# A change to a kernel

A Trainium2 kernel in raw Bass. Each change is traced through the code before it is run; then its result is given, and at the end why.

## The inputs

From the reference program:

~~~python
D_MODEL = 2048
BATCH = 1
SEQ = 256
DEPTH = 1
CHUNK = 64
Q_BLOCK = 128
D_MIX = D_MODEL
A_HEADS = 8
A_DK = 64
A_DV = 2 * A_DK
A_WIDTH = A_HEADS * A_DV
B_HEADS = 4
B_WIDTH = D_MIX - A_WIDTH
B_DV = B_WIDTH // B_HEADS
B_DK = B_DV // 2
GATE_RANK = 16
GATE_TAU = 16.0
N_BUCKETS = 32
MAX_DISTANCE = 256
N_GROUPS = 4
EXPERTS_PER_GROUP = 8
N_EXPERTS = N_GROUPS * EXPERTS_PER_GROUP
TOP_K = 2
D_EXPERT = D_MODEL // 4
MOE_BLOCK = 128
EPS = 1e-6
NEG_INF = -1e30
SZ_QA = A_HEADS * 2 * A_DK
SZ_KA = A_HEADS * 2 * A_DK
SZ_VA = A_WIDTH
SZ_QB = B_HEADS * B_DK
SZ_KB = B_HEADS * B_DK
SZ_VB = B_WIDTH
SZ_RB = B_WIDTH
SZ_ZB = GATE_RANK
D_IN = SZ_QA + SZ_KA + SZ_VA + SZ_QB + SZ_KB + SZ_VB + SZ_RB + SZ_ZB
kernel_name = "hybrid_diffattn_gla_hmoe_block"
_drawn_inputs = setup_inputs
def setup_inputs(seed: int = 0) -> dict:
    key = jax.random.key(seed)
    ks = jax.random.split(key, 26)
    f32 = jnp.float32
    nrm = lambda k, shape, s: jax.random.normal(k, shape, f32) * s
    gain = lambda k, shape: 1.0 + 0.05 * jax.random.normal(k, shape, f32)
    D, L = D_MODEL, DEPTH
    return {
        "x": nrm(ks[0], (BATCH, SEQ, D), 1.0),
        "c": nrm(ks[1], (BATCH, D), 1.0),
        "rel_bias": nrm(ks[2], (N_BUCKETS, A_HEADS), 0.5),
        "w_ada": nrm(ks[3], (L, D, 6 * D), 0.5 * D ** -0.5),
        "b_ada": nrm(ks[4], (L, 6 * D), 0.02),
        "g_pre_mix": gain(ks[5], (L, D)),
        "g_post_mix": gain(ks[6], (L, D)),
        "w_in": nrm(ks[7], (L, D, D_IN), D ** -0.5),
        "w_alpha": nrm(ks[8], (L, GATE_RANK, B_HEADS * B_DK), GATE_RANK ** -0.5),
        "b_alpha": nrm(ks[9], (L, B_HEADS * B_DK), 0.1),
        "lam_q1": nrm(ks[10], (L, A_DK), 0.1),
        "lam_k1": nrm(ks[11], (L, A_DK), 0.1),
        "lam_q2": nrm(ks[12], (L, A_DK), 0.1),
        "lam_k2": nrm(ks[13], (L, A_DK), 0.1),
        "g_sub_a": gain(ks[14], (L, A_DV)),
        "g_norm_b": gain(ks[15], (L, B_DV)),
        "w_out": nrm(ks[16], (L, D_MIX, D), D_MIX ** -0.5),
        "g_pre_ffn": gain(ks[17], (L, D)),
        "g_post_ffn": gain(ks[18], (L, D)),
        "w_router_g": nrm(ks[19], (L, D, N_GROUPS), D ** -0.5),
        "b_router_g": nrm(ks[20], (L, N_GROUPS), 0.01),
        "w_router_e": nrm(ks[21], (L, D, N_EXPERTS), D ** -0.5),
        "b_router_e": nrm(ks[22], (L, N_EXPERTS), 0.01),
        "w1": nrm(ks[23], (L, N_EXPERTS, D, D_EXPERT), D ** -0.5),
        "w3": nrm(ks[24], (L, N_EXPERTS, D, D_EXPERT), D ** -0.5),
        "w2": nrm(ks[25], (L, N_EXPERTS, D_EXPERT, D), D_EXPERT ** -0.5),
    }
def setup_inputs(seed=0):
    import zlib
    import numpy as np
    out = dict(_drawn_inputs(seed))
    spreads = {}
    factors = {'lam_q1': 4.51, 'g_post_ffn': 3.868, 'b_router_g': 8.0, 'b_router_e': 3.975}
    for name, (base, spread) in spreads.items():
        noise = np.random.default_rng([zlib.crc32(name.encode()), seed]).standard_normal(out[name].shape)
        drawn = base * np.exp(spread * noise) if base else spread * noise
        out[name] = __import__('jax').numpy.asarray(drawn.astype(out[name].dtype))
    for name, factor in factors.items():
        out[name] = (out[name] * factor).astype(out[name].dtype)
    return out
~~~

## The kernel

This version passes the check below. Parts that the changes do not touch are left out, as marked.

~~~python
import math
from contextlib import ExitStack
import numpy as np
import concourse.bass as bass
from concourse import mybir
D = 2048
S = 256
P = 128
TT = S // P
KD = D // P
CHUNK = 64
A_HEADS, A_DK, A_DV = 8, 64, 128
B_HEADS, B_DK, B_DV = 4, 128, 256
GATE_RANK, GATE_TAU = 16, 16.0
N_BUCKETS, MAX_DISTANCE = 32, 256
N_GROUPS, PER_GROUP = 4, 8
NE = N_GROUPS * PER_GROUP
# ... lines 18 to 22 left out
ROWS = 32
MAX_TILES = NE + (2 * S - NE) // ROWS + 1
UNIT = 8192
REL = 2 * S - 1
SKEW = 384
C_ID, C_LT, C_SUF, C_ONE, C_IOTA, C_THR, C_TOK, C_NH, C_HALF, C_BKT = 0, 128, 256, 384, 512, 544, 552, 554, 558, 560
C_KEEP = C_BKT
C_ALL = C_BKT + 512
ORDER = [0, 2, 4, 1, 3, 5, 7, 6, 8, 9, 10, 11]
# ... lines 32 to 37 stand in the diff
    return 4 * (g // 2) + i % 4, g % 2
def t5_bucket(rel):
    nb = N_BUCKETS // 2
    exact = nb // 2
# ... lines 42 to 87 left out
def build(nc, a, out):
    f32, i32, u32 = mybir.dt.float32, mybir.dt.int32, mybir.dt.uint32
    ALU, ACT, AX = mybir.AluOpType, mybir.ActivationFunctionType, mybir.AxisListType
# ... lines 91 to 94 left out
    with ctx:
        def sb(name, shape, dt=f32):
            return ctx.enter_context(nc.sbuf_tensor(name, shape, dt))
        def sem(name):
            return ctx.enter_context(nc.semaphore(name))
        def dram(name, shape, dt=f32):
            return nc.dram_tensor(name, shape, dt, kind="Internal")
        stream = sb("stream", [P, 5, UNIT])
        resid = sb("resid", [P, TT, D])
        acc = sb("acc", [P, D])
        wk = sb("wk", [P, 4096])
        cst = sb("cst", [P, C_KEEP])
        wr = sb("wr", [P, KD, N_GROUPS + NE])
        br = sb("br", [P, N_GROUPS + NE])
# ... lines 109 to 111 left out
        mod = sb("mod", [P, 6, KD])
# ... lines 113 to 115 left out
        st = sb("st", [P, 96])
        cums = sb("cums", [1, NE + 1], i32)
# ... lines 118 to 120 left out
        ident = cst[:, C_ID:C_ID + P]
        ones = cst[:, C_ONE:C_ONE + P]
        def view(t, lo, n, c):
            return t[:, lo:lo + n * c].rearrange("p (n c) -> p n c", n=n)
# ... lines 125 to 131 stand in the diff
        gl = resid[:, :, :].rearrange("p t d -> p (t d)")
        kdec, state = view(gl, 0, TT, 512), view(gl, 1024, B_HEADS, B_DV)
        la, tmp = view(gl, 2048, TT, 512), gl[:, 3072:4096]
        bias = view(wk, 0, A_HEADS, S)
        sc, pr = view(wk, 2048, 2, S), view(wk, 2560, 2, S)
        pd, pdT, on = wk[:, 3072:3328], wk[:, 3328:3584], view(wk, 3584, 4, A_DV)
        walpha, balpha, bkt = wk[0:GATE_RANK, 2048:2560], wk[:, 2560:3072], wk[0:N_BUCKETS, 3072:3584]
        zbT = wk[0:GATE_RANK, 3072:3328]
        wzb = view(s3, 7168, KD, GATE_RANK)
        relb, relrow, lamw = wk[0:N_BUCKETS, 3584:3592], wk[0:A_HEADS, 3600:3984], wk[:, 0:256]
        g1b = wk[:, 0:D]
        xe = view(wk, 2048, KD, ROWS)
        ab, eh, hid, ye = wk[:, 2560:2816], view(wk, 2816, 2, 64), view(wk, 2944, 2, 64), wk[:, 3072:3584]
# ... lines 145 to 155 stand in the diff
            v = wk[:, D + lo:D + lo + int(np.prod(shape))]
            if name in ("gi", "ei"):
                v = v.bitcast(u32)
            if len(shape) == 2:
                v = v.rearrange("p (a b) -> p a b", a=shape[0])
            if len(shape) == 3:
                v = v.rearrange("p (a b c) -> p a b c", a=shape[0], b=shape[1])
            return v
        def fin_rows(j):
            return stream[:, 0, D * j:D * j + D]
        ps = ctx.enter_context(nc.psum_tensor("ps", [P, 8, 512], f32))
        def bank(b, *dims):
            if not dims:
                return ps[:, b, :]
# ... lines 170 to 176 stand in the diff
        unit_in = [sem(f"unit_in{i}") for i in range(3)]
        ada_done = sem("ada_done")
        act_c, dve_c, pool_c = sem("act_chain"), sem("dve_chain"), sem("pool_chain")
        relrow_ps, relrow_sb, masked = sem("relrow_ps"), sem("relrow_sb"), sem("masked")
        c_exp = sem("c_exp")
        xsq, xr, xn = sem("xsq"), sem("xr"), sem("xn")
        xT_ps, xT_sb = sem("xT_ps"), sem("xT_sb")
        mod_ps, mod_sb = sem("mod_ps"), sem("mod_sb")
        hT_ready = sem("hT_ready")
        zb_ps, zb_sb, z_ps, z_abs, z_ln, la_sb = sem("zb_ps"), sem("zb_sb"), sem("z_ps"), sem("z_abs"), sem("z_ln"), sem("la_sb")
        suf_ps, suf_exp, kdec_sb = sem("suf_ps"), sem("suf_exp"), sem("kdec_sb")
        proj_ps, proj_sb = sem("proj_ps"), sem("proj_sb")
        s_ps, s_sb, p_max, p_exp, pd_sb = sem("s_ps"), sem("s_sb"), sem("p_max"), sem("p_exp"), sem("pd_sb")
        pdT_ps, pdT_sb, o_ps, o_sq, o_rs, o_sb = sem("pdT_ps"), sem("pdT_sb"), sem("o_ps"), sem("o_sq"), sem("o_rs"), sem("o_sb")
        oT_ps, oT_sb = sem("oT_ps"), sem("oT_sb")
        lam_sum, lam_exp = sem("lam_sum"), sem("lam_exp")
        kv_ps, state_sb, gla_ps = sem("kv_ps"), sem("state_sb"), sem("gla_ps")
# ... lines 194 to 203 stand in the diff
        w1_in, w3_in, w2_in = [sem("w1_in0"), sem("w1_in1")], [sem("w3_in0"), sem("w3_in1")], sem("w2_in")
# ... lines 205 to 212 stand in the diff
        w1 = a["w1"].rearrange("l e (p k) f -> (l e) p (k f)", p=P)
        w3 = a["w3"].rearrange("l e (p k) f -> (l e) p (k f)", p=P)
        w2 = a["w2"].rearrange("l e (k p) n -> (l e) p k n", p=P)
        x_d = a["x"].rearrange("b (t p) d -> (b p) t d", p=P)
        out_d = out.rearrange("b (t p) d -> (b p) t d", p=P)
        def row_bcast(ap, n):
            return bass.AP(tensor=ap.tensor, offset=ap.offset, ap=[[0, P], [1, n]])
# ... lines 220 to 245 left out
        def _(sp):
            def wait_used(item):
                if item[0] == "ada":
                    sp.wait_ge(ada_done, 4 * MODS.index(item[1]) + item[2] + 1)
                elif item[0] == "proj":
                    sp.wait_ge(proj_ps, 2 * item[1] + 2)
                else:
                    sp.wait_ge(proj_ps, 24 + 2 * item[1] + 2)
            for n, item in enumerate(STREAM):
# ... lines 255 to 258 left out
                if item[0] == "ada":
                    _, m, q = item
                    sp.dma_start(dst.rearrange("p (k n) -> p k n", k=4), w_ada[:, 4 * q:4 * q + 4, m, :]).then_inc(unit_in[s], 16)
                elif item[0] == "proj":
                    c = ORDER[item[1]]
                    sp.dma_start(dst.rearrange("p (k n) -> p k n", k=KD), w_in[:, :, 512 * c:512 * c + 512]).then_inc(unit_in[s], 16)
                else:
                    u = item[1]
                    sp.dma_start(dst.rearrange("p (k n) -> p k n", k=KD), w_out[:, :, 512 * u:512 * u + 512]).then_inc(unit_in[s], 16)
            for n in range(len(STREAM) - 3, len(STREAM)):
                wait_used(STREAM[n])
                if n % 3 == 0:
                    sp.dma_start(W1[0], w1[0]).then_inc(w1_in[0], 16)
                elif n % 3 == 1:
                    sp.dma_start(W1[1], w1[1]).then_inc(w1_in[1], 16)
# ... lines 274 to 287 stand in the diff
                    done = sp.value_load(cums[0:1, bass.ds(e - 1, 1)], min_val=1, max_val=MAX_TILES)
                    sp.wait_ge(ye_ps, done)
                    sp.dma_start(W1[b], w_unit(e, w1)).then_inc(w1_in[b], 16)
                    sp.dma_start(W3[b], w_unit(e, w3)).then_inc(w3_in[b], 16)
                    done = sp.value_load(cums[0:1, bass.ds(e, 1)], min_val=1, max_val=MAX_TILES)
# ... lines 293 to 302 stand in the diff
            pe.wait_ge(par_in, 16 * len(params))
            nc.tensor.matmul(bank(4)[0:A_HEADS, 0:384], relb, bkt[:, 0:384], start=True, stop=True).then_inc(relrow_ps, 1)
            for t in range(TT):
                pe.wait_ge(xn, t + 1)
# ... lines 307 to 313 left out
            for item in SCHED:
                kind = item[0]
                if kind == "mod":
# ... lines 317 to 320 left out
                    last.then_inc(mod_ps, 1)
# ... lines 322 to 395 left out
                elif kind == "gla":
                    n = item[1]
                    t, lo = n // 2, CHUNK * (n % 2)
                    if n == 0:
                        pe.wait_ge(kdec_sb, 1)
                        pe.wait_ge(mod_sb, MODS.index(4) + 1)
                        pe.wait_ge(oT_sb, 4)
                        pe.wait_ge(proj_sb, 24)
# ... lines 404 to 412 left out
                elif kind == "glanorm":
                    t = item[1]
                    pe.wait_ge(gla_sb, t + 1)
                    for j in range(2):
                        if t:
                            pe.wait_ge(glaT_sb, j + 1)
                        for k in range(4):
                            last = nc.tensor.transpose(bank(6 + j, 4, P)[:, k, :], rb[:, t, P * (4 * j + k):P * (4 * j + k) + P], ident)
                        last.then_inc(glaT_ps, 1)
                elif kind == "wout":
                    u = item[1]
                    s, n = SLOT[("wout", u)]
                    w = stream[:, s, :].rearrange("p (k n) -> p k n", k=KD)
# ... lines 426 to 431 stand in the diff
                            lhs = (oTa if k < 8 else oTb)[:, k % 8, P * t:P * t + P]
                            last = nc.tensor.matmul(bank(fill % 2), lhs, w[:, k, :], start=(k == 0), stop=(k == KD - 1))
# ... lines 434 to 451 stand in the diff
            lt = cst[:, C_LT:C_LT + P]
            nc.tensor.matmul(rk[:, 0, :], lt, R("M")[:, 0, :], start=True, stop=True)
            nc.tensor.matmul(rk[:, 1, :], ones, R("M")[:, 0, :], start=True, stop=False)
            nc.tensor.matmul(rk[:, 1, :], lt, R("M")[:, 1, :], start=False, stop=True)
            nc.tensor.matmul(rk[:, 2, :], ones, R("M")[:, 0, :], start=True, stop=False)
            nc.tensor.matmul(rk[:, 2, :], ones, R("M")[:, 1, :], start=False, stop=True).then_inc(rank_ps, 1)
# ... lines 458 to 470 stand in the diff
            turn_rows()
            pe.wait_ge(route_sb, 1)
            with pe.Fori(0, NE // 2) as i:
                for b in range(2):
                    lo = pe.value_load(cums[0:1, bass.ds(2 * i + b, 1)], min_val=0, max_val=MAX_TILES)
                    hi = pe.value_load(cums[0:1, bass.ds(2 * i + b + 1, 1)], min_val=1, max_val=MAX_TILES)
# ... lines 477 to 481 left out
                    with pe.Fori(lo, hi) as t:
# ... lines 483 to 488 left out
                        pe.wait_ge(pick_sb, t + 2)
# ... lines 490 to 494 left out
                        pe.wait_ge(rows_sb, t + 2)
# ... lines 496 to 505 left out
        def _(dve):
# ... lines 507 to 512 left out
            def link(ins):
                step(ins)
                settle()
# ... lines 516 to 520 left out
            def prepare():
# ... lines 522 to 524 left out
                V.tensor_reduce(lamv[:, 0:2], lw[:, 0:4:2, :], axis=AX.X, op=ALU.add).then_inc(lam_sum, 1)
# ... lines 526 to 531 left out
                for t in range(TT):
                    dve.wait_ge(xr, t + 1)
                    V.tensor_scalar(resid[:, t, :], resid[:, t, :], st[:, 2 + t:3 + t], None, ALU.mult).then_inc(xn, 1)
            def accumulate(m, q):
# ... lines 536 to 538 left out
                if q == 0 and MODS.index(m):
                    dve.wait_ge(mod_ps, MODS.index(m))
                for k in range(4):
                    col = cc[:, 2, 4 * q + k:4 * q + k + 1]
                    if 4 * q + k == 0:
                        ins = V.tensor_scalar(acc[:, :], w[:, k, :], col, None, ALU.mult)
                    else:
                        ins = V.scalar_tensor_tensor(out=acc[:, :], in0=w[:, k, :], scalar=col, in1=acc[:, :], op0=ALU.mult, op1=ALU.add)
                    if k < 3:
# ... lines 548 to 557 stand in the diff
                    if j == 0:
                        prepare()
                    dve.wait_ge(mod_ps, j + 1)
                    V.tensor_tensor(mod[:, m, :], bank(6)[:, 16 * m:16 * m + 16], bada[:, m, :], ALU.add).then_inc(mod_sb, 1)
                    dve.wait_ge(mod_sb, j + 1)
                    if m == 1 or m == 4:
                        link(V.scalar_tensor_tensor(out=mod[:, m, :], in0=mod[:, m, :], scalar=1.0, in1=gains[:, 0 if m == 1 else 2, :], op0=ALU.add, op1=ALU.mult))
                    if m == 2 or m == 5:
                        V.tensor_tensor(mod[:, m, :], mod[:, m, :], gains[:, 1 if m == 2 else 3, :], ALU.mult).then_inc(g_sb, 1)
                elif kind == "modulate":
                    dve.wait_ge(xT_sb, 8)
                    for k in range(KD):
                        ins = V.tensor_scalar(hT[:, k, :], hT[:, k, :], mod[:, 1, k:k + 1], mod[:, 0, k:k + 1], ALU.mult, ALU.add)
                    ins.then_inc(hT_ready, 1)
                elif kind == "alpha":
                    dve.wait_ge(late_in, 32)
                    for t in range(TT):
                        dve.wait_ge(z_ps, t + 1)
                        link(V.tensor_tensor(la[:, t, :], bank(2 + t), balpha, ALU.add))
                        V.scalar_tensor_tensor(out=tmp[:, 512 * t:512 * t + 512], in0=la[:, t, :], scalar=-1.0, in1=la[:, t, :],
                                               op0=ALU.mult, op1=ALU.max).then_inc(z_abs, 1)
# ... lines 579 to 582 left out
                elif kind == "kdec":
                    dve.wait_ge(suf_exp, 3)
                    dve.wait_ge(proj_sb, 14)
                    for t in range(TT):
                        ins = V.tensor_tensor(kdec[:, t, :], kdec[:, t, :], kb[:, t, :], ALU.mult)
                    ins.then_inc(kdec_sb, 1)
                elif kind == "att":
# ... lines 590 to 614 left out
                    if i % 4 == 2 and i >= 6:
                        g = (i - 6) // 4
                        dve.wait_ge(oT_ps, g + 1)
                        V.tensor_scalar(oTa[:, 4 * (g // 2):4 * (g // 2) + 4, P * (g % 2):P * (g % 2) + P], bank(5, 4, P), gsub[:, 0:1], None,
                                        ALU.mult).then_inc(oT_sb, 1)
                elif kind == "gla":
                    n = item[1]
                    if n == 0:
                        for t in range(TT):
# ... lines 624 to 626 left out
                            V.tensor_tensor(rb[:, t, :], rb[:, t, :], tmp, ALU.mult).then_inc(rb_sb, 1)
                    dve.wait_ge(kv_ps, n + 1)
                    for h in range(B_HEADS):
                        kv = bank(6 + h // 2, 2, B_DV)[:, h % 2, :]
                        if n == 0:
                            ins = V.tensor_copy(state[:, h, :], kv)
                        else:
                            ins = V.scalar_tensor_tensor(out=state[:, h, :], in0=state[:, h, :], scalar=st[:, DECAY(n, h):DECAY(n, h) + 1], in1=kv,
                                                         op0=ALU.mult, op1=ALU.add)
                    ins.then_inc(state_sb, 1)
                    dve.wait_ge(state_sb, n + 1)
                elif kind == "glanorm":
                    t = item[1]
                    dve.wait_ge(gla_rs, t + 1)
                    dve.wait_ge(rb_sb, 2)
                    for h in range(B_HEADS):
                        r = rb[:, t, B_DV * h:B_DV * h + B_DV]
# ... lines 644 to 672 stand in the diff
                link(V.max_index(R("gi")[:, t, :], R("gm")[:, t, :], g8[:, t, :]))
            V.tensor_scalar(R("ng"), R("gm")[:, :, 0:1], -1.0, None, ALU.mult).then_inc(g_max, 1)
            link(V.tensor_copy(R("gf"), R("gi")[:, :, 0:1]))
            for t in range(TT):
                link(V.tensor_scalar(R("sel")[:, t, :], cst[:, C_IOTA:C_IOTA + 4], R("gf")[:, t, :], None, ALU.is_equal))
                link(V.tensor_tensor(R("eg")[:, t], L[:, t, 4:36].rearrange("p (g e) -> p g e", g=4),
# ... lines 679 to 682 left out
            V.tensor_tensor(R("d2"), R("em")[:, :, 1:2], R("em")[:, :, 0:1], ALU.subtract).then_inc(e_max, 1)
            link(V.tensor_copy(R("ef"), R("ei")[:, :, 0:2]))
            for t in range(TT):
# ... lines 686 to 689 left out
                ins = V.tensor_tensor(R("M")[:, t, :], R("oh")[:, t, 0, :], R("oh")[:, t, 1, :], ALU.add)
                if t == TT - 1:
                    ins.then_inc(m_sb, 1)
# ... lines 693 to 700 left out
            link(V.tensor_copy(R("cnt"), rk[:, 2, :]))
            link(V.tensor_tensor(R("cmp"), R("cnt").unsqueeze(2).to_broadcast((P, NE, 8)),
                                 cst[:, C_THR:C_THR + 8].unsqueeze(1).to_broadcast((P, NE, 8)), ALU.is_gt))
            link(V.tensor_reduce(R("nt"), R("cmp"), axis=AX.X, op=ALU.add))
            link(V.tensor_scalar(R("nt"), R("nt"), 1.0, None, ALU.max))
            link(V.memset(R("zero"), 0.0))
            link(V.tensor_tensor_scan(R("cum"), R("nt"), R("zero"), 0.0, ALU.add, ALU.add))
            link(V.memset(cums[0:1, 0:1], 0))
            link(V.tensor_copy(cums[0:1, 1:NE + 1], R("cum")[0:1, :]))
            link(V.tensor_tensor(R("base"), R("cum"), R("nt"), ALU.subtract))
            for t in range(TT):
                link(V.scalar_tensor_tensor(out=R("pos")[:, t, :], in0=R("base"), scalar=float(ROWS), in1=rk[:, t, :], op0=ALU.mult, op1=ALU.add))
# ... lines 713 to 716 left out
            V.tensor_copy(gates[:, :, :], R("w")).then_inc(route_sb, 1)
            dve.wait_ge(route_sb, 1)
            total = dve.value_load(cums[0:1, NE:NE + 1], min_val=NE, max_val=MAX_TILES)
            iota = cst[:, C_IOTA:C_IOTA + ROWS].unsqueeze(1).to_broadcast((P, 2 * TT, ROWS))
            rel4 = rel[:, :, :].rearrange("p t j -> p (t j)").unsqueeze(2).to_broadcast((P, 2 * TT, ROWS))
            def picks():
# ... lines 723 to 734 stand in the diff
            V.tensor_tensor(xe4, xe_ps4, by_column(4), ALU.mult).then_inc(xe_t, 1)
            dve.wait_ge(xe_t, 1)
# ... lines 737 to 746 stand in the diff
                hp = bank(2, 2, P)
                V.tensor_scalar_add(eh, eh, 1.0).then_inc(h_t, 1)
                dve.wait_ge(h_t, 3 * t + 1)
                V.reciprocal(eh, eh).then_inc(h_t, 1)
                dve.wait_ge(h_t, 3 * t + 2)
                V.tensor_tensor(eh, hp[:, :, 0:64], eh, ALU.mult).then_inc(h_t, 1)
                dve.wait_ge(h_t, 3 * t + 3)
                V.tensor_tensor(hid, hp[:, :, 64:128], eh, ALU.mult).then_inc(hid_sb, 1)
                dve.wait_ge(xe_ps, t + 2)
                V.tensor_tensor(xe4, xe_ps4, by_column(4), ALU.mult).then_inc(xe_t, 1)
                dve.wait_ge(xe_t, t + 2)
                V.tensor_tensor(xe4, xe4, by_column(3), ALU.add).then_inc(xe_sb, 1)
            for t in range(TT):
                dve.wait_ge(fin_rows_in[t], 32)
# ... lines 761 to 771 stand in the diff
            def link(ins):
                ins.then_inc(act_c, 1)
                n_c[0] += 1
                act.wait_ge(act_c, n_c[0])
            A = nc.scalar.activation
# ... lines 777 to 779 left out
            for t in range(TT):
                act.dma_start(resid[:, t, :], x_d[:, t, :]).then_inc(x_in, 16)
            act.wait_ge(c_in, 16)
            A(cc[:, 1, :], cc[:, 0, :], ACT.Exp, scale=-1.0).then_inc(c_exp, 1)
            act.wait_ge(x_in, 32)
            for t in range(TT):
                A(junk1, resid[:, t, :], ACT.Square, accum_out=st[:, t:t + 1]).then_inc(xsq, 1)
                act.wait_ge(xsq, t + 1)
            act.wait_ge(lam_sum, 1)
            A(lamv[:, 2:4], lamv[:, 0:2], ACT.Exp).then_inc(lam_exp, 1)
# ... lines 790 to 792 left out
            for t in range(TT):
                for j in range(4):
                    act.wait_ge(xT_ps, 4 * t + j + 1)
                    A(hT[:, 4 * j:4 * j + 4, P * t:P * t + P], bank(j, 4, P), ACT.Copy).then_inc(xT_sb, 1)
            act.wait_ge(skew_out, 16)
# ... lines 798 to 803 stand in the diff
                if kind == "alpha":
                    act.wait_ge(zb_ps, 1)
                    A(zbT[:, :], bank(5)[0:GATE_RANK, 0:S], ACT.Copy).then_inc(zb_sb, 1)
                    for t in range(TT):
                        act.wait_ge(z_abs, t + 1)
                        link(A(tmp[:, 512 * t:512 * t + 512], tmp[:, 512 * t:512 * t + 512], ACT.Exp, scale=-1.0))
                        A(tmp[:, 512 * t:512 * t + 512], tmp[:, 512 * t:512 * t + 512], ACT.Ln, bias=ones[:, 0:1]).then_inc(z_ln, 1)
                    for t in range(TT):
                        act.wait_ge(suf_ps, t + 1)
                        A(kdec[:, t, :], bank(4 + t), ACT.Exp, scale=1.0 / GATE_TAU).then_inc(suf_exp, 1)
                    act.wait_ge(suf_ps, 3)
                    A(st[:, 32:48], bank(7)[:, 0:16], ACT.Exp, scale=1.0 / GATE_TAU).then_inc(suf_exp, 1)
                elif kind == "proj":
# ... lines 817 to 820 left out
                    if c in TRANSPOSED:
# ... lines 822 to 824 left out
                        scale = B_DK ** -0.5 if c == 6 else 1.0
                    else:
                        dst = {4: (va, 0), 5: (va, 512), 7: (kb, 0), 8: (vb, 0), 9: (vb, 512), 10: (rb, 0), 11: (rb, 512)}[c]
                        dst = dst[0][:, half, dst[1]:dst[1] + 512]
                        scale = 1.0
                    A(dst, src, ACT.Copy, scale=scale).then_inc(proj_sb, 1)
                    fill += 1
                elif kind == "att":
                    i = item[1]
                    if 1 <= i < ATT + 1:
# ... lines 835 to 837 left out
                        A(pdT[:, 0:P * (b + 1)], bank(7)[:, 0:P * (b + 1)], ACT.Copy).then_inc(pdT_sb, 1)
                    if i < ATT:
# ... lines 840 to 842 left out
                        if i:
                            act.wait_ge(pd_sb, i)
                        for m in range(2):
                            ins = A(pr[:, m, 0:nk], sc[:, m, 0:nk], ACT.Exp, bias=st[:, 8 + m:9 + m], accum_out=st[:, 10 + m:11 + m])
                        ins.then_inc(p_exp, 1)
                    if i % 4 == 1 and i >= 5:
                        g = (i - 5) // 4
                        act.wait_ge(o_ps, 4 * g + 4)
                        for j in range(4):
                            ins = A(tmp[:, 0:A_DV], bank(4, 4, A_DV)[:, j, :], ACT.Square, accum_out=st[:, 16 + j:17 + j])
                            if j < 3:
                                link(ins)
                        ins.then_inc(o_sq, 1)
                        act.wait_ge(o_sq, g + 1)
# ... lines 857 to 862 stand in the diff
                                act.wait_ge(rb_sb, t)
                            A(tmp, rb[:, t, :], ACT.Exp, scale=-1.0).then_inc(rb_exp, 1)
                elif kind == "glanorm":
# ... lines 866 to 870 left out
                    for h in range(B_HEADS):
                        ins = A(tmp[:, 0:B_DV], bank(2 + 2 * t + h // 2, 2, B_DV)[:, h % 2, :], ACT.Square, accum_out=st[:, 24 + h:25 + h])
                        if h < B_HEADS - 1:
                            link(ins)
                    ins.then_inc(gla_sq, 1)
                    act.wait_ge(gla_sq, t + 1)
                    for j in range(2):
                        act.wait_ge(glaT_ps, 2 * t + j + 1)
                        for r in range(2):
                            ins = A(oTb[:, 4 * j + r:4 * j + 4:2, P * t:P * t + P], bank(6 + j, 4, P)[:, r::2, :], ACT.Copy, scale=gnb[:, r:r + 1])
                        ins.then_inc(glaT_sb, 1)
# ... lines 882 to 887 stand in the diff
                        A(y[:, t, 512 * u:512 * u + 512], bank(fill % 2), ACT.Copy).then_inc(proj_sb, 1)
# ... lines 889 to 912 stand in the diff
            act.wait_ge(e_max, 1)
            A(R("e2"), R("d2"), ACT.Exp).then_inc(r_exp2, 1)
            act.wait_ge(route_sb, 1)
            act.wait_ge(ys_zero, 16)
            total = act.value_load(cums[0:1, NE:NE + 1], min_val=NE, max_val=MAX_TILES)
            def tile(t, first):
                act.wait_ge(ab_ps, t + 1)
                A(ab, bank(1)[:, 0:256], ACT.Copy).then_inc(ab_sb, 1)
                act.wait_ge(h_ps, t + 1)
                A(eh, bank(2, 2, P)[:, :, 0:64], ACT.Exp, scale=-1.0).then_inc(h_exp, 1)
                act.wait_ge(ye_ps, t + 1)
                if not first:
                    act.wait_ge(ye_out, 64 * t)
                A(ye, bank(3), ACT.Copy).then_inc(ye_sb, 1)
                act.wait_ge(ye_sb, t + 2)
                for g in range(4):
                    act.dma_start(ys[bass.ds(t * ROWS, ROWS), 512 * g:512 * g + 512], ye[32 * g:32 * g + 32, :]).then_inc(ye_out, 16)
            tile(0, True)
            with act.Fori(1, total) as t:
                tile(t, False)
            for t in range(TT):
                act.wait_ge(fin_sum, t + 1)
# ... lines 935 to 941 stand in the diff
            n_c = [0]
            def rms(src, dst, width):
                n = src.shape[1]
                nc.gpsimd.tensor_scalar(dst, src, 1.0 / width, EPS, ALU.mult, ALU.add).then_inc(pool_c, 1)
                n_c[0] += 1
                pool.wait_ge(pool_c, n_c[0])
                return nc.gpsimd.tensor_tensor(dst, dst, cst[:, C_NH:C_NH + n], ALU.pow)
# ... lines 949 to 951 left out
            for t in range(TT):
                pool.wait_ge(xsq, t + 1)
                rms(st[:, t:t + 1], st[:, 2 + t:3 + t], D).then_inc(xr, 1)
            pool.wait_ge(bias_in, 16)
            pool.memset(bias[0:CHUNK, :, S - CHUNK:S], NEG).then_inc(masked, 1)
            for item in SCHED:
                kind = item[0]
                if kind == "mod" and item[1] == 2:
                    pool.wait_ge(g_sb, 1)
                    pool.dma_start(gdram[0, :, :], mod[:, 2, :]).then_inc(g1_out, 16)
                elif kind == "mod" and item[1] == 5:
                    pool.wait_ge(g_sb, 2)
                    pool.dma_start(gdram[1, :, :], mod[:, 5, :]).then_inc(g2_out, 16)
                elif kind == "att" and item[1] % 4 == 1 and item[1] >= 5:
# ... lines 966 to 969 left out
                    rms(st[:, 16:20], st[:, 20:24], A_DV).then_inc(o_rs, 1)
                elif kind == "glanorm":
                    t = item[1]
                    pool.wait_ge(gla_sq, t + 1)
                    rms(st[:, 24:28], st[:, 28:32], B_DV).then_inc(gla_rs, 1)
            pool.wait_ge(oT_sb, 4)
            pool.memset(ye, 0.0).then_inc(ye_sb, 1)
# ... lines 977 to 985 stand in the diff
            pool.wait_ge(ys_zero, 16)
            total = pool.value_load(cums[0:1, NE:NE + 1], min_val=NE, max_val=MAX_TILES)
            pool.wait_ge(ye_out, 64 * total)
            pool.nop(nofuse=True)
            for j in range(2 * TT):
                pool.indirect_dma_start(fin_rows(j), None, ys[:, :], bass.IndirectOffsetOnAxis(ap=slots[:, j:j + 1], axis=0)).then_inc(fin_rows_in[j // 2], 16)
            for t in range(TT):
                pool.wait_ge(fin_sq, t + 1)
                rms(st[:, 66 + t:67 + t], st[:, 70 + t:71 + t], D).then_inc(fin_rs, 1)
# ... lines 995 to 1007 left out
~~~

## The check

Each version is built for the chip and then run in the instruction-level simulator with its race detector on. The run must end, and the outputs must be finite and agree with the reference within bounds. A version can fail by a data race, a semaphore race, a deadlock, NaN or inf, wrong values, a read of memory that it has not written, or a refusal by the build. The simulator fills memory that was never written with NaN and refuses most reads of bytes that still belong to an earlier tile. The race detector takes semaphore waits and drains, with what follows from them, as order. Queue order serves between TensorE's matmuls and transposes, except in the row-tile case below; on another engine it does not order a compute instruction's write after an earlier compute instruction's read, whatever the distance. It also counts as data races, when nothing orders them, two engines on one PSUM bank and 32-partition quadrant, reads included; two matmuls from different row tiles of one tiling mode into one bank and quadrant; and two Pool instructions in which different Q7 cores both read or both write the same 16 partitions, the cores being counted from each operand's start partition. A wait on an engine's compute instruction covers its earlier compute instructions. Most reads of SBUF or PSUM bytes last written under another tensor's name are refused, padding included.

## Change 1, to the kernel above

~~~diff
--- before.py
+++ after.py
@@ -32,6 +32,7 @@
 TRANSPOSED = {0, 1, 2, 3, 6}
 ATT = 2 * A_HEADS
 HEADS_READY = [6, 12]
+X1T_BANK = [[2, 3, 4, 5], [6, 7, 0, 1]]
 MODS = [0, 1, 2, 3, 4, 5]
 def head_block(i):
     g = i // 4
@@ -125,7 +126,7 @@
         s3, s4 = stream[:, 3, :], stream[:, 4, :]
         va, vb, rb = view(s3, 0, TT, 1024), view(s3, 2048, TT, 1024), view(s3, 4096, TT, 1024)
         kb, qbT = view(s3, 6144, TT, 512), view(s3, 7168, B_HEADS, S)
-        y, h2T = view(s3, 0, TT, D), view(s3, 4096, KD, S)
+        y, x1T = view(s3, 0, TT, D), view(s3, 4096, KD, S)
         hT, qaT, kaT = view(s4, 0, KD, S), view(s4, 4096, A_HEADS, S), view(s4, 6144, A_HEADS, S)
         oTa, oTb = qaT, view(s4, 0, 8, S)
         junk1 = s4[:, 4096:4096 + D]
@@ -145,11 +146,11 @@
         xp = wk[:, 3584:4096]
         wrf = wr[:, :, :].rearrange("p k n -> p (k n)")
         hit, pick = view(wrf, 0, 2 * TT, ROWS), view(wrf, 256, TT, ROWS)
-        x1r, g2b = view(stream[:, 2, :], 0, TT, D), stream[:, 2, 2 * D:3 * D]
-        normed = resid[:, :, :].rearrange("p t (k q) -> p t k q", k=KD)
+        g2b = acc[:, :]
+        rows = resid[:, :, :].rearrange("p t (q k) -> p t k q", k=KD)
         RSHAPES = dict(L=(TT, 36), g8=(TT, 8), gm=(TT, 8), gi=(TT, 8), ng=(TT, 1), gf=(TT, 1), sel=(TT, 4), eg=(TT, 4, 8), es=(TT, 8),
                        em=(TT, 8), ei=(TT, 8), d2=(TT, 1), ef=(TT, 2), ex=(TT, 2), oh=(TT, 2, NE), M=(TT, NE), w=(TT, 2), e2=(TT, 1),
-                       gs=(TT, 1), ge=(TT, 4), cnt=(NE,), cmp=(NE, 8), nt=(NE,), zero=(NE,), cum=(NE,), base=(NE,), pos=(TT, NE))
+                       gs=(TT, 1), shw=(KD, 36), shs=(36,), ge=(TT, 4), cnt=(NE,), cmp=(NE, 8), nt=(NE,), zero=(NE,), cum=(NE,), base=(NE,), pos=(TT, NE))
         def R(name):
             lo = sum(int(np.prod(v)) for k, v in RSHAPES.items() if list(RSHAPES).index(k) < list(RSHAPES).index(name))
             shape = RSHAPES[name]
@@ -170,7 +171,6 @@
             return ps[:, b, 0:dims[0] * dims[1]].rearrange("p (n c) -> p n c", n=dims[0])
         skew = dram("skew", [A_HEADS, P, SKEW])
         gdram = dram("gdram", [2, P, KD])
-        x1d = dram("x1d", [P, TT, D])
         ys = dram("ys", [MAX_TILES * ROWS, D])
         c_in, const_in, x_in, par_in, late_in = sem("c_in"), sem("const_in"), sem("x_in"), sem("par_in"), sem("late_in")
         bias_in, skew_out = sem("bias_in"), sem("skew_out")
@@ -194,10 +194,10 @@
         rb_exp, rb_sb, gla_sq, gla_rs, gla_sb = sem("rb_exp"), sem("rb_sb"), sem("gla_sq"), sem("gla_rs"), sem("gla_sb")
         glaT_ps, glaT_sb = sem("glaT_ps"), sem("glaT_sb")
         g_sb, g1_out, g2_out, g1_in, g2_in, xre_in = sem("g_sb"), sem("g1_out"), sem("g2_out"), sem("g1_in"), sem("g2_in"), sem("xre_in")
-        y_tot, y_sum, y_rs, x1_sb, x1_sq, x1_rs, h2_sb, x1_out = sem("y_tot"), sem("y_sum"), sem("y_rs"), sem("x1_sb"), sem("x1_sq"), sem("x1_rs"), sem("h2_sb"), sem("x1_out")
-        h2T_ps, h2T_dve, h2T_act = sem("h2T_ps"), sem("h2T_dve"), sem("h2T_act")
-        pick_sb, pick_c, rows_ps, rows_sb, ys_zero, ye_out, h2_kept = (
-            sem("pick_sb"), sem("pick_c"), sem("rows_ps"), sem("rows_sb"), sem("ys_zero"), sem("ye_out"), sem("h2_kept"))
+        y_tot, y_sum, y_rs, x1_sb, x1_sq, x1_rs = sem("y_tot"), sem("y_sum"), sem("y_rs"), sem("x1_sb"), sem("x1_sq"), sem("x1_rs")
+        x1T_ps, x1T_dve, x1T_act, shs_sb, shs_ps, wr_sb = sem("x1T_ps"), sem("x1T_dve"), sem("x1T_act"), sem("shs_sb"), sem("shs_ps"), sem("wr_sb")
+        pick_sb, pick_c, rows_ps, rows_sb, ys_zero, ye_out = (
+            sem("pick_sb"), sem("pick_c"), sem("rows_ps"), sem("rows_sb"), sem("ys_zero"), sem("ye_out"))
         log_ps, g_max, r_exp1, e_max, r_exp2, m_sb, rank_ps, route_sb = (
             sem("log_ps"), sem("g_max"), sem("r_exp1"), sem("e_max"), sem("r_exp2"), sem("m_sb"), sem("rank_ps"),
             sem("route_sb"))
@@ -205,8 +205,8 @@
         xe_ps, xe_t, xe_sb, ab_ps, ab_sb, h_ps, h_exp, h_t, hid_sb, ye_ps, ye_sb = (
             sem("xe_ps"), sem("xe_t"), sem("xe_sb"), sem("ab_ps"), sem("ab_sb"), sem("h_ps"), sem("h_exp"), sem("h_t"),
             sem("hid_sb"), sem("ye_ps"), sem("ye_sb"))
-        fin_rows_in, fin_sum, fin_in, fin_sq, fin_rs, fin_sb, fin_out = (
-            [sem("fin_rows_in0"), sem("fin_rows_in1")], sem("fin_sum"), sem("fin_in"), sem("fin_sq"), sem("fin_rs"), sem("fin_sb"), sem("fin_out"))
+        fin_rows_in, fin_sum, fin_sq, fin_rs, fin_sb, fin_out = (
+            [sem("fin_rows_in0"), sem("fin_rows_in1")], sem("fin_sum"), sem("fin_sq"), sem("fin_rs"), sem("fin_sb"), sem("fin_out"))
         w_ada = a["w_ada"].rearrange("l (p k) (m n) -> (l p) k m n", p=P, m=6)
         w_in = a["w_in"].rearrange("l (p k) n -> (l p) k n", p=P)
         w_out = a["w_out"].rearrange("l (k p) n -> (l p) k n", p=P)
@@ -274,14 +274,17 @@
                 else:
                     sp.dma_start(W3[0], w3[0]).then_inc(w3_in[0], 16)
             sp.wait_ge(proj_ps, 24 + 8)
+            sp.wait_ge(x1_sq, 1)
             sp.dma_start(W2.rearrange("p (k n) -> p k n", k=4), w2[0]).then_inc(w2_in, 16)
             sp.wait_ge(log_ps, 1)
-            sp.wait_ge(h2_kept, TT)
             sp.dma_start(W3[1], w3[1]).then_inc(w3_in[1], 16)
             sp.wait_ge(route_sb, 1)
             done = sp.value_load(cums[0:1, 1:2], min_val=1, max_val=MAX_TILES)
             sp.wait_ge(ye_ps, done)
             sp.dma_start(W2.rearrange("p (k n) -> p k n", k=4), w2[1]).then_inc(w2_in, 16)
+            sp.wait_ge(g2_out, 16)
+            sp.wait_ge(x1_sq, TT)
+            sp.dma_start(g2b, row_bcast(gdram[1, :, :], D)).then_inc(g2_in, 16)
             with sp.Fori(1, NE // 2) as i:
                 for b in range(2):
                     e = 2 * i + b
@@ -293,10 +296,6 @@
                     sp.wait_ge(ye_ps, done)
                     sp.dma_start(W2.rearrange("p (k n) -> p k n", k=4),
                                  w2[bass.ds(e, 1)].rearrange("e p k n -> (e p) k n")).then_inc(w2_in, 16)
-            done = sp.value_load(cums[0:1, NE - 1:NE], min_val=1, max_val=MAX_TILES)
-            sp.wait_ge(ye_ps, done)
-            sp.dma_start(x1r, x1d[:, :, :]).then_inc(fin_in, 16)
-            sp.dma_start(g2b, row_bcast(gdram[1, :, :], D)).then_inc(fin_in, 16)
         @block.tensor
         def _(pe):
             pe.wait_ge(const_in, 32)
@@ -426,6 +425,9 @@
                     pe.wait_ge(unit_in[s], 16 * (n + 1))
                     if u == 0:
                         pe.wait_ge(glaT_sb, 4)
+                    if u == 2:
+                        pe.wait_ge(shs_sb, 1)
+                        nc.tensor.matmul(bank(5)[:, 0:36], ones, R("shs"), start=True, stop=True).then_inc(shs_ps, 1)
                     for t in range(TT):
                         pe.wait_ge(proj_sb, fill - 1)
                         for k in range(KD):
@@ -434,18 +436,21 @@
                         last.then_inc(proj_ps, 1)
                         fill += 1
             for t in range(TT):
-                pe.wait_ge(h2_sb, t + 1)
+                pe.wait_ge(x1_sb, t + 1)
+                if t:
+                    pe.wait_ge(proj_sb, 24 + 8)
+                    pe.wait_ge(mod_sb, 6)
                 for j in range(4):
-                    if t:
-                        pe.wait_ge(h2T_act if j % 2 else h2T_dve, j // 2 + 1)
                     for k in range(4):
-                        last = nc.tensor.transpose(bank(2 + j, 4, P)[:, k, :], y[:, t, 4 * j + k::KD], ident)
-                    last.then_inc(h2T_ps, 1)
-            pe.wait_ge(h2T_dve, 4)
-            pe.wait_ge(h2T_act, 4)
-            for t in range(TT):
+                        last = nc.tensor.transpose(bank(X1T_BANK[t][j], 4, P)[:, k, :], rows[:, t, 4 * j + k, :], ident)
+                    last.then_inc(x1T_ps, 1)
+            pe.wait_ge(wr_sb, 1)
+            for t in range(TT):
+                pe.wait_ge(x1T_act, 4 if t == 0 else 6)
+                if t:
+                    pe.wait_ge(x1T_dve, 2)
                 for k in range(KD):
-                    last = nc.tensor.matmul(bank(0, TT, 36)[:, t, :], h2T[:, k, P * t:P * t + P], wr[:, k, :], start=(k == 0), stop=(k == KD - 1))
+                    last = nc.tensor.matmul(bank(2, TT, 36)[:, t, :], x1T[:, k, P * t:P * t + P], wr[:, k, :], start=(k == 0), stop=(k == KD - 1))
             last.then_inc(log_ps, 1)
             pe.wait_ge(m_sb, 1)
             rk = bank(1, 4, NE)
@@ -458,13 +463,12 @@
             def pick_rows():
                 for t2 in range(TT):
                     for g in range(4):
-                        last = nc.tensor.matmul(bank(0)[32 * g:32 * g + 32, :], pick[:, t2, :], normed[:, t2, 4 * g:4 * g + 4, :], start=(t2 == 0), stop=(t2 == TT - 1))
+                        last = nc.tensor.matmul(bank(0)[32 * g:32 * g + 32, :], pick[:, t2, :], rows[:, t2, 4 * g:4 * g + 4, :], start=(t2 == 0), stop=(t2 == TT - 1))
                 last.then_inc(rows_ps, 1)
             def turn_rows():
                 for j in range(4):
                     last = nc.tensor.transpose(bank(4, 4, P)[:, j, :], xp[:, P * j:P * j + P], ident)
                 last.then_inc(xe_ps, 1)
-            pe.wait_ge(h2_kept, TT)
             pe.wait_ge(pick_sb, 1)
             pick_rows()
             pe.wait_ge(rows_sb, 1)
@@ -548,10 +552,30 @@
                         link(ins)
                 ins.then_inc(ada_done, 1)
                 dve.wait_ge(ada_done, 4 * MODS.index(m) + q + 1)
+            def gain_y(u, t):
+                dve.wait_ge(proj_sb, 24 + 2 * u + t + 1)
+                dve.wait_ge(g1_in, 16)
+                c = slice(512 * u, 512 * u + 512)
+                link(V.tensor_tensor(y[:, t, c], y[:, t, c], g1b[:, c], ALU.mult))
+            def total_of(t):
+                dve.wait_ge(y_sum, 7 + t)
+                V.tensor_reduce(st[:, 56 + t:57 + t], st[:, 48 + 4 * t:52 + 4 * t], axis=AX.X, op=ALU.add).then_inc(y_tot, 1)
             for item in SCHED:
                 kind = item[0]
                 if kind == "ada":
                     accumulate(item[1], item[2])
+                elif kind == "wout":
+                    u = item[1]
+                    if u == 0:
+                        link(V.tensor_tensor(R("shw"), wr[:, :, :], mod[:, 3, :].unsqueeze(2).to_broadcast((P, KD, 36)), ALU.mult))
+                        V.tensor_reduce(R("shs"), R("shw").rearrange("p k n -> p n k"), axis=AX.X, op=ALU.add).then_inc(shs_sb, 1)
+                        V.tensor_tensor(wr[:, :, :], wr[:, :, :], mod[:, 4, :].unsqueeze(2).to_broadcast((P, KD, 36)), ALU.mult).then_inc(wr_sb, 1)
+                    else:
+                        for t in range(TT):
+                            gain_y(u - 1, t)
+                    if u == 3:
+                        dve.wait_ge(shs_ps, 1)
+                        link(V.tensor_tensor(br[:, :], br[:, :], bank(5)[:, 0:36], ALU.add))
                 elif kind == "mod":
                     m = item[1]
                     j = MODS.index(m)
@@ -644,29 +668,23 @@
                         ins = V.scalar_tensor_tensor(out=r, in0=bank(2 + 2 * t + h // 2, 2, B_DV)[:, h % 2, :], scalar=st[:, 28 + h:29 + h], in1=r,
                                                      op0=ALU.mult, op1=ALU.mult)
                     ins.then_inc(gla_sb, 1)
-            dve.wait_ge(y_sum, 8)
-            V.tensor_reduce(st[:, 56:58], st[:, 48:56].rearrange("p (t u) -> p t u", t=TT), axis=AX.X, op=ALU.add).then_inc(y_tot, 1)
-            dve.wait_ge(g1_in, 16)
-            dve.wait_ge(xre_in, 16)
-            dve.wait_ge(y_rs, 1)
-            dve.wait_ge(proj_sb, 24 + 8)
-            for t in range(TT):
-                link(V.scalar_tensor_tensor(out=y[:, t, :], in0=y[:, t, :], scalar=st[:, 58 + t:59 + t], in1=g1b, op0=ALU.mult, op1=ALU.mult))
-                V.tensor_tensor(resid[:, t, :], resid[:, t, :], y[:, t, :], ALU.add).then_inc(x1_sb, 1)
-            for t in range(TT):
-                dve.wait_ge(x1_rs, t + 1)
-                V.tensor_scalar(y[:, t, :], resid[:, t, :], st[:, 62 + t:63 + t], None, ALU.mult).then_inc(h2_sb, 1)
-            for t in range(TT):
-                for j in (0, 2):
-                    dve.wait_ge(h2T_ps, 4 * t + j + 1)
-                    for k in range(4):
-                        ins = V.tensor_scalar(h2T[:, 4 * j + k, P * t:P * t + P], bank(2 + j, 4, P)[:, k, :], mod[:, 4, 4 * j + k:4 * j + k + 1],
-                                              mod[:, 3, 4 * j + k:4 * j + k + 1], ALU.mult, ALU.add)
-                    ins.then_inc(h2T_dve, 1)
+            gain_y(3, 0)
+            for t in range(TT):
+                total_of(t)
+                dve.wait_ge(y_rs, t + 1)
+                dve.wait_ge(xre_in, 16)
+                V.scalar_tensor_tensor(out=resid[:, t, :], in0=y[:, t, :], scalar=st[:, 58 + t:59 + t], in1=resid[:, t, :], op0=ALU.mult, op1=ALU.add).then_inc(x1_sb, 1)
+                if t == 0:
+                    gain_y(3, 1)
+            for j in (0, 2):
+                dve.wait_ge(x1T_ps, 4 + j + 1)
+                V.tensor_copy(x1T[:, 4 * j:4 * j + 4, P:2 * P], bank(X1T_BANK[1][j], 4, P)).then_inc(x1T_dve, 1)
             dve.wait_ge(log_ps, 1)
+            dve.wait_ge(x1_rs, TT)
             L, g8 = R("L"), R("g8")
             link(V.memset(g8, -3.0e38))
-            link(V.tensor_tensor(L, bank(0, TT, 36), br[:, :].unsqueeze(1).to_broadcast((P, TT, 36)), ALU.add))
+            for t in range(TT):
+                link(V.scalar_tensor_tensor(out=L[:, t, :], in0=bank(2, TT, 36)[:, t, :], scalar=st[:, 62 + t:63 + t], in1=br[:, :], op0=ALU.mult, op1=ALU.add))
             link(V.tensor_copy(g8[:, :, 0:4], L[:, :, 0:4]))
             for t in range(TT):
                 link(V.max(R("gm")[:, t, :], g8[:, t, :]))
@@ -723,12 +741,15 @@
                 return V.tensor_tensor(hit, iota, rel4, ALU.is_equal)
             def both():
                 return V.tensor_tensor(pick, hit[:, 0::2, :], hit[:, 1::2, :], ALU.add)
+            def normed():
+                return V.tensor_tensor(pick, pick, st[:, 62:64].unsqueeze(2).to_broadcast((P, TT, ROWS)), ALU.mult)
             def by_column(m):
                 return mod[:, m, :].rearrange("p (g j) -> p j g", g=4).unsqueeze(3).to_broadcast((P, 4, 4, ROWS))
             xe4 = xe.rearrange("p (g j) r -> p j g r", g=4)
             xe_ps4 = bank(4, 4, P).rearrange("p j (g r) -> p j g r", g=4)
             link(picks())
-            both().then_inc(pick_sb, 1)
+            link(both())
+            normed().then_inc(pick_sb, 1)
             dve.wait_ge(rows_ps, 1)
             V.tensor_copy(xp, bank(0)).then_inc(rows_sb, 1)
             dve.wait_ge(xe_ps, 1)
@@ -737,10 +758,12 @@
             V.tensor_tensor(xe4, xe4, by_column(3), ALU.add).then_inc(xe_sb, 1)
             with dve.Fori(0, total) as t:
                 V.tensor_scalar_add(rel[:, :, :], rel[:, :, :], -float(ROWS)).then_inc(pick_c, 1)
-                dve.wait_ge(pick_c, 2 * t + 1)
+                dve.wait_ge(pick_c, 3 * t + 1)
                 picks().then_inc(pick_c, 1)
-                dve.wait_ge(pick_c, 2 * t + 2)
-                both().then_inc(pick_sb, 1)
+                dve.wait_ge(pick_c, 3 * t + 2)
+                both().then_inc(pick_c, 1)
+                dve.wait_ge(pick_c, 3 * t + 3)
+                normed().then_inc(pick_sb, 1)
                 dve.wait_ge(rows_ps, t + 2)
                 V.tensor_copy(xp, bank(0)).then_inc(rows_sb, 1)
                 dve.wait_ge(h_exp, t + 1)
@@ -761,11 +784,12 @@
                 ga, gb = fin_rows(2 * t), fin_rows(2 * t + 1)
                 link(V.tensor_scalar(ga, ga, gates[:, t, 0:1], None, ALU.mult))
                 V.scalar_tensor_tensor(out=ga, in0=gb, scalar=gates[:, t, 1:2], in1=ga, op0=ALU.mult, op1=ALU.add).then_inc(fin_sum, 1)
-            dve.wait_ge(fin_in, 32)
+                dve.wait_ge(fin_sq, t + 1)
+                dve.wait_ge(g2_in, 16)
+                link(V.tensor_tensor(ga, ga, g2b, ALU.mult))
             for t in range(TT):
                 dve.wait_ge(fin_rs, t + 1)
-                link(V.scalar_tensor_tensor(out=fin_rows(2 * t), in0=fin_rows(2 * t), scalar=st[:, 70 + t:71 + t], in1=g2b, op0=ALU.mult, op1=ALU.mult))
-                V.tensor_tensor(x1r[:, t, :], x1r[:, t, :], fin_rows(2 * t), ALU.add).then_inc(fin_sb, 1)
+                V.scalar_tensor_tensor(out=resid[:, t, :], in0=fin_rows(2 * t), scalar=st[:, 70 + t:71 + t], in1=resid[:, t, :], op0=ALU.mult, op1=ALU.add).then_inc(fin_sb, 1)
         @block.scalar
         def _(act):
             n_c = [0]
@@ -798,6 +822,12 @@
             act.dma_start(bias, bass.AP(tensor=skew[:, :, :].tensor, offset=P - 1, ap=[[SKEW - 1, P], [P * SKEW, A_HEADS], [1, S]])).then_inc(bias_in, 16)
             act.dma_start(walpha, a["w_alpha"][0]).then_inc(late_in, 16)
             act.dma_start(balpha, row_bcast(a["b_alpha"], 512)).then_inc(late_in, 16)
+            def squares(t):
+                act.wait_ge(x1_sb, t + 1)
+                if t:
+                    act.wait_ge(mod_ps, 6)
+                A(acc[:, :] if t else s4[:, D:2 * D], resid[:, t, :], ACT.Square, accum_out=st[:, 60 + t:61 + t]).then_inc(x1_sq, 1)
+                act.wait_ge(x1_sq, t + 1)
             fill = 0
             for item in SCHED:
                 kind = item[0]
@@ -857,6 +887,9 @@
                 elif kind == "gla":
                     n = item[1]
                     if n == 0:
+                        act.wait_ge(g1_out, 16)
+                        act.wait_ge(pd_sb, ATT)
+                        act.dma_start(g1b, row_bcast(gdram[0, :, :], D)).then_inc(g1_in, 16)
                         act.wait_ge(proj_sb, 24)
                         for t in range(TT):
                             if t:
@@ -882,6 +915,8 @@
                 elif kind == "wout":
                     u = item[1]
                     for t in range(TT):
+                        if (u, t) == (3, 1):
+                            squares(0)
                         act.wait_ge(proj_ps, fill + 1)
                         A(y[:, t, 512 * u:512 * u + 512], bank(fill % 2), ACT.Square, accum_out=st[:, 48 + 4 * t + u:49 + 4 * t + u]).then_inc(y_sum, 1)
                         act.wait_ge(y_sum, 2 * u + t + 1)
@@ -889,24 +924,12 @@
                         fill += 1
                     if u == 0:
                         act.dma_start(resid[:, :, :], x_d).then_inc(xre_in, 16)
-                        act.wait_ge(g1_out, 16)
-                        act.dma_start(g1b, row_bcast(gdram[0, :, :], D)).then_inc(g1_in, 16)
-            for t in range(TT):
-                act.wait_ge(x1_sb, t + 1)
-                A(h2T[:, 0:8, :], resid[:, t, :].rearrange("p (k n) -> p k n", k=8), ACT.Square, accum_out=st[:, 60 + t:61 + t]).then_inc(x1_sq, 1)
-                act.wait_ge(x1_sq, t + 1)
-            act.dma_start(x1d[:, :, :], resid[:, :, :]).then_inc(x1_out, 16)
-            for t in range(TT):
-                for j in (1, 3):
-                    act.wait_ge(h2T_ps, 4 * t + j + 1)
-                    for k in range(4):
-                        ins = A(h2T[:, 4 * j + k, P * t:P * t + P], bank(2 + j, 4, P)[:, k, :], ACT.Identity,
-                                scale=mod[:, 4, 4 * j + k:4 * j + k + 1], bias=mod[:, 3, 4 * j + k:4 * j + k + 1])
-                    ins.then_inc(h2T_act, 1)
-            act.wait_ge(x1_out, 16)
-            act.wait_ge(h2_sb, TT)
-            for t in range(TT):
-                A(normed[:, t], y[:, t, :].rearrange("p (q k) -> p k q", k=KD), ACT.Copy).then_inc(h2_kept, 1)
+            for t in range(TT):
+                for j in (range(4) if t == 0 else (1, 3)):
+                    act.wait_ge(x1T_ps, 4 * t + j + 1)
+                    A(x1T[:, 4 * j:4 * j + 4, P * t:P * t + P], bank(X1T_BANK[t][j], 4, P), ACT.Copy).then_inc(x1T_act, 1)
+                if t == 0:
+                    squares(1)
             act.wait_ge(g_max, 1)
             for t in range(TT):
                 link(A(R("ge")[:, t, :], R("L")[:, t, 0:4], ACT.Exp, bias=R("ng")[:, t, :], accum_out=R("gs")[:, t, :]))
@@ -935,7 +958,7 @@
                 A(fin_rows(2 * t + 1), fin_rows(2 * t), ACT.Square, accum_out=st[:, 66 + t:67 + t]).then_inc(fin_sq, 1)
             for t in range(TT):
                 act.wait_ge(fin_sb, t + 1)
-                act.dma_start(out_d[:, t, :], x1r[:, t, :]).then_inc(fin_out, 16)
+                act.dma_start(out_d[:, t, :], resid[:, t, :]).then_inc(fin_out, 16)
             act.wait_ge(fin_out, 32)
         @block.gpsimd
         def _(pool):
@@ -977,9 +1000,9 @@
             pool.wait_ge(ye_sb, 1)
             pool.dma_start(ys[NE * ROWS:MAX_TILES * ROWS, :].rearrange("(p r) (g n) -> p (r g) n", p=P, g=4),
                            ye.unsqueeze(1).to_broadcast((P, 4 * (MAX_TILES - NE) * ROWS // P, 512))).then_inc(ys_zero, 16)
-            pool.wait_ge(y_tot, 1)
-            rms(st[:, 56:58], st[:, 58:60], D).then_inc(y_rs, 1)
-            for t in range(TT):
+            for t in range(TT):
+                pool.wait_ge(y_tot, t + 1)
+                rms(st[:, 56 + t:57 + t], st[:, 58 + t:59 + t], D).then_inc(y_rs, 1)
                 pool.wait_ge(x1_sq, t + 1)
                 rms(st[:, 60 + t:61 + t], st[:, 62 + t:63 + t], D).then_inc(x1_rs, 1)
             pool.wait_ge(route_sb, 1)
~~~

### Trace

1. The diff in order.
 - `X1T_BANK` gives two sets of PSUM banks, 2-5 and 6, 7, 0, 1.
 - `h2T` becomes `x1T`, at s3[4096:8192].
 - `g2b` moves to `acc`. `normed` becomes `rows`, a view of `resid`. `x1r` goes.
 - `RSHAPES` gains `shw=(KD, 36)` and `shs=(36,)` ahead of `ge`.
 - `x1d` and the semaphores `h2_*`, `x1_out` and `fin_in` go. `x1T_*`, `shs_*` and `wr_sb` arrive.
 - SP: W2 waits for `x1_sq`, W3[1] loses `h2_kept`, and the `g2b` load moves up.
 - PE: a `shs` matmul into bank 5, transposes of raw x1, logits in bank 2, and picks from `rows`.
 - DVE: `gain_y`, `total_of`, folding of `mod` into `wr`, x1 in place in `resid`, logits scaled by `st[62:64]`, `normed()` on the pick, and a new ending.
 - ACT: `squares`, an earlier `g1b` load, and x1T copies. Output leaves from `resid`.
 - Pool: per-t `y_rs` and `x1_rs`.

2. Does the t=0 chain close? ACT at (3,0) raises `y_sum` to 7 and `proj_sb` to 31. DVE runs `gain_y(3, 0)` (31 = 24+6+0+1), then `total_of(0)` on `y_sum` 7. Pool answers with `y_rs` 1, and DVE raises `x1_sb` 1. Only then does ACT pass `squares(0)`, placed before (3,1), and go on to `y_sum` 8 and `proj_sb` 32. DVE's `gain_y(3, 1)` and `total_of(1)` need exactly those. Pool waits for `x1_sq` 1 between its two `y_rs`, and ACT gives it in `squares(0)`. There is no cycle.

3. Is the junk output of `squares(0)` safe while PE still multiplies? It writes s4[2048:4096]. `oTb` is s4[0:2048] and `oTa` starts at 4096. W2 waits for `x1_sq` 1 before its load. For t=1 the junk goes to `acc`, and `x1_sb` follows DVE's whole SCHED loop, so accumulation is over. The `g2b` load into `acc` waits for `x1_sq` 2.

4. PSUM for x1T: t=0 uses 2-5, t=1 uses 6, 7, 0, 1 behind `proj_sb` 32 and `mod_sb` 6. Bank 5 also held the shs product, read by DVE at u=3 before `x1_sb` 1, which the transposes await. Logits enter bank 2 after `x1T_act` 4, which counts the t=0 copies out of bank 2. For t=1, `x1T_act` 6 and `x1T_dve` 2 cover the other halves. Both logits groups are closed one after the other, so the second `start` clears bits that no open group needs.

5. Algebra: logits = rstd·(x1·(mod4·wr)) + sum of mod3·wr + br. `shs` sums k inside a partition and `ones` sums partitions. `rows` with its (q k) split selects columns k, k+16 and so on, matching the (p k) layout of `wr` and of w1. `normed()` carries rstd on the pick. The `pick_c` counts run 3t+1, 3t+2, 3t+3: three increments per trip, so trip 1 starts at 4. That agrees.

6. `RSHAPES` now places `ge` and everything after it 612 columns higher. Offsets from wk[2048]: L 72, g8 88, gm 104, gi 120, ng 122, gf 124, sel 132, eg 196, es 212, em 228, ei 244, d2 246, ef 250, ex 254, oh 382, M 446, w 450, e2 452, gs 454 (ends). Then shw runs 454-1030, shs 1030-1066, ge 1066-1074, cnt to 1106, cmp to 1362, nt 1394, zero 1426, cum 1458, base 1490, pos 1554. In `wk`: shw 2502-3078, shs 3078-3114, ge 3114-3122, cnt 3122-3154, cmp 3154-3410, pos to 3602. Before the change the last byte was at column 2990.

7. Which tensors live there? `ye` is `wk[:, 3072:3584]`, and `xp` starts at 3584. Old R stopped short of `ye`; new R lies over it. Who uses `ye` early? Pool: `pool.memset(ye, 0.0).then_inc(ye_sb, 1)`, then `pool.wait_ge(ye_sb, 1)` and a DMA out of `ye` into the tail of `ys`, raising `ys_zero` by 16.

8. Is the memset ordered against shw and shs? Pool reaches it after its own SCHED loop, which waits for `g_sb` 2. The place of mod 5 in SCHED is left out. If it precedes wout 0, the memset is unordered with DVE's `R("shw")` and `R("shs")` writes; between wout 0 and 2, it can race PE's read of `shs`. If it follows wout 3, DVE's `shs_ps` wait orders both. This one stays open.

9. Does the DMA's read of `ye` have an order with later writers, wherever mod 5 stands? Pool issues it before its `y_rs` increments, but issuing is not completing. The Trainium skill's DMA page says the full completion count is what shows that a DMA is done. The printed waits for `ys_zero` are in ACT after `route_sb`, and in Pool after `route_sb`.

10. The writers before that: ACT, after `act.wait_ge(g_max, 1)`, writes `R("ge")[:, t, :]` at 3114-3122. `g_max` comes from DVE, which waited for `log_ps`, `x1_rs`, `y_rs` and chain links; in the printed lines none descends from `ys_zero`. DVE then writes `cnt` by `link(V.tensor_copy(R("cnt"), rk[:, 2, :]))` at 3122-3154, and `cmp`, `nt`, `zero`, `cum` and `base`, all before `route_sb`. All lie in columns that the DMA reads. Lines 693 to 700 are left out, but `ge` is written before them. So a write by ACT meets a DMA read that nothing orders.

11. Could timing hide it? The detector counts only waits and drains as order, so an early DMA end would not matter. Values would probably survive, since the `ys` tail only needs to be finite where no slot points.

12. Remaining places. `pos` 3538-3602 overlaps `xp`, but DVE writes `xp` itself after `rows_ps`, behind its linked uses of `pos`. The `g1b` load into wk[0:2048] waits for `pd_sb` 16, after the last bias use. At the end, `g2_in` covers `g2b`, `fin_sq` comes before `ga` is rescaled, and `resid` is last read by picks before the closing add.

13. Weighing: the `ye` DMA against `ge`, then `cnt` and `cmp`, is unordered on every schedule that the printed lines allow. The memset against shw and shs is a second possible race, met earlier. Both are data races in SBUF, caused by the enlarged `RSHAPES` reaching past column 3072. The forecast is a data race.

Verdict before the run: it fails with a data race (chance of passing: 6 in 100).

### Result

The version failed with a data race.

~~~text
RaceCondition: Single-core race (core 0)
WRITE(wk) without proper synchronization with prior op READ(wk) that updates ys_zero to 16, but this WRITE only waited on ys_zero >= 0. The prior op is SDMA packets on SWDGE queue 0 (qPoolDynamic) engines 0,1,2,3,4,5,6,7,8,9,10,11,12,13,14,15 (#20 on engine 0).
Prior Instruction I-3045 :  PL DMACopy wait:S[ye_sb]>=1 out=[dt.float32@ys_set+2097152:[[512, 2048], [1, 1], [1, 512]]] in=[dt.float32@wk_set+3072:[[4096, 128], [0, 16], [1, 512]]] queue=qPoolDynamic mode=Copy oob_is_err=True cce_op=AluOpType.bypass single_packet=False ant_dge_precooked=False  update:S[ys_zero]+=16
Current Instruction I-2900 : ACT Activation wait:S[g_max]>=1 out=[dt.float32@wk_set+3114:[[4096, 128], [1, 4]], dt.float32@wk_set+2500:[[4096, 128], [1, 1]]] in=[dt.float32@wk_set+2048:[[4096, 128], [1, 4]], dt.float32@wk_set+2168:[[4096, 128], [1, 1]], 1, 0] func=ActivationFunctionType.Exp  update:S[act_chain]++1
~~~

## Trying a fix

Step 10 found this: Pool's DMA I-3045 reads `wk` columns 3072-3584, and ACT's I-2900 writes `ge` at 3114, with `ys_zero` waited only to 0. Repair: `R` must end below 3072, and `shw` and `shs` too, which also removes step 8's memset hazard.

~~~diff
--- before.py
+++ after.py
@@ -148,8 +148,9 @@
         hit, pick = view(wrf, 0, 2 * TT, ROWS), view(wrf, 256, TT, ROWS)
         g2b = acc[:, :]
+        shw, shs = view(wk, 2460, KD, 36), wk[:, 3036:3072]
         rows = resid[:, :, :].rearrange("p t (q k) -> p t k q", k=KD)
         RSHAPES = dict(L=(TT, 36), g8=(TT, 8), gm=(TT, 8), gi=(TT, 8), ng=(TT, 1), gf=(TT, 1), sel=(TT, 4), eg=(TT, 4, 8), es=(TT, 8),
                        em=(TT, 8), ei=(TT, 8), d2=(TT, 1), ef=(TT, 2), ex=(TT, 2), oh=(TT, 2, NE), M=(TT, NE), w=(TT, 2), e2=(TT, 1),
-                       gs=(TT, 1), shw=(KD, 36), shs=(36,), ge=(TT, 4), cnt=(NE,), cmp=(NE, 8), nt=(NE,), zero=(NE,), cum=(NE,), base=(NE,), pos=(TT, NE))
+                       gs=(TT, 1), ge=(TT, 4), cnt=(NE,), cmp=(NE, 8), nt=(NE,), zero=(NE,), cum=(NE,), base=(NE,), pos=(TT, NE))
         def R(name):
             lo = sum(int(np.prod(v)) for k, v in RSHAPES.items() if list(RSHAPES).index(k) < list(RSHAPES).index(name))
@@ -428,5 +429,5 @@
                     if u == 2:
                         pe.wait_ge(shs_sb, 1)
-                        nc.tensor.matmul(bank(5)[:, 0:36], ones, R("shs"), start=True, stop=True).then_inc(shs_ps, 1)
+                        nc.tensor.matmul(bank(5)[:, 0:36], ones, shs, start=True, stop=True).then_inc(shs_ps, 1)
                     for t in range(TT):
                         pe.wait_ge(proj_sb, fill - 1)
@@ -568,6 +569,6 @@
                     u = item[1]
                     if u == 0:
-                        link(V.tensor_tensor(R("shw"), wr[:, :, :], mod[:, 3, :].unsqueeze(2).to_broadcast((P, KD, 36)), ALU.mult))
-                        V.tensor_reduce(R("shs"), R("shw").rearrange("p k n -> p n k"), axis=AX.X, op=ALU.add).then_inc(shs_sb, 1)
+                        link(V.tensor_tensor(shw, wr[:, :, :], mod[:, 3, :].unsqueeze(2).to_broadcast((P, KD, 36)), ALU.mult))
+                        V.tensor_reduce(shs, shw.rearrange("p k n -> p n k"), axis=AX.X, op=ALU.add).then_inc(shs_sb, 1)
                         V.tensor_tensor(wr[:, :, :], wr[:, :, :], mod[:, 4, :].unsqueeze(2).to_broadcast((P, KD, 36)), ALU.mult).then_inc(wr_sb, 1)
                     else:
~~~

`R` ends at 2990 again, and `shw` plus `shs` fill 2460-3072 exactly, so neither meets `ye`. The fold is over before `R` is reused: DVE waits for `shs_ps` and links follow the reduce. The new overlap with `sc` is only columns 2460-2502, likely ordered by the attention waits. The routing tail and the new ending have not been run yet; their counts agree by reading, so a hidden fault there is the main risk. Chance of passing: 83 in 100.

The patched version passed the check.

The pass confirms that with `R` back at 2990 and the two names inside 2460 to 3072 nothing reported is left, in the simulator only, since the patched version was not run on a chip. The patch cures the fault by space: no wait is added and no part of the change is given up. That `sc` is done with columns 2460 to 2502 before `shw` is written rested on left-out attention lines.

## Why change 1 failed

The deciding rule is the DMA page's: only the full completion count shows that a DMA is done. Pool's later increments follow the issue of the DMA, not its end, and ACT's own wait for that count comes after its write.

In the earlier passing kernel the same DMA and the same write were kept apart by space alone, since `R` stopped short of `ye`.

On a chip the overlap is real too. Whether an output suffers is unclear: the bytes go to `ys` rows that the later tiles may or may not use, and the code that fills `slots` is left out.

The trace in hindsight. The trace's forecast was right. Steps 6, 9 and 10 decided it, and they hold.

Step 8 rested on left-out SCHED order, as it said: the memset of `ye` against `shw` (last six columns, 3072 to 3078) and `shs` (3078 to 3114). The report does not name it. The patched version does not have it, since `shs` now ends at 3072, where `ye` begins. Step 11's "probably survive" is a guess.

To carry over. When entries are added to a table of packed scratch offsets, recompute the end of the table and compare it with each neighbouring view of the same tensor. A DMA still reading such a neighbour does not count as done at its issue; its completion semaphore's full count shows that it is done.
